# A change to a kernel

A Trainium2 kernel in raw Bass. Each change is traced through the code before it is run; then its result is given, and at the end why.

## The inputs

From the reference program:

~~~python
D_MODEL = 1024
BATCH = 1
SEQ = 256
DEPTH = 2
N_MIXERS = 2
N_DIFF_LAYERS = (DEPTH + 1) // 2
N_NSA_LAYERS = DEPTH // 2
DEEPNORM_ALPHA = (2 * DEPTH) ** 0.25
DEEPNORM_BETA = (8 * DEPTH) ** -0.25
LN_EPS = 1e-5
RMS_EPS = 1e-5
NEG_INF = -1e30
FORCED_SCORE = 1e6
DIFF_HEADS = 8
DIFF_HEAD_DIM = 64
DIFF_V_DIM = 2 * DIFF_HEAD_DIM
DIFF_Q_BLOCK = 128
NSA_HEADS = 16
NSA_GROUPS = 4
NSA_HEAD_DIM = 64
NSA_CMP_LEN = 32
NSA_CMP_STRIDE = 16
NSA_CMP_HIDDEN = 128
NSA_SLC_LEN = 64
NSA_SLC_TOPK = 16
NSA_WINDOW = 512
NSA_Q_BLOCK = 64
FFN_HIDDEN = -(-8 * D_MODEL // (3 * 256)) * 256
kernel_name = 'hybrid_diffattn_nsa_deepnorm_adaln'
~~~

The reference program's inputs, by name, type and shape:

~~~text
x: float32 [1, 256, 1024]
c: float32 [1, 1024]
diff_w_in: float32 [1, 1024, 3072]
diff_w_out: float32 [1, 1024, 1024]
diff_lam_q1: float32 [1, 64]
diff_lam_k1: float32 [1, 64]
diff_lam_q2: float32 [1, 64]
diff_lam_k2: float32 [1, 64]
diff_subln_g: float32 [1, 128]
nsa_w_in: float32 [1, 1024, 2608]
nsa_cmp_pos_k: float32 [1, 32, 64]
nsa_cmp_pos_v: float32 [1, 32, 64]
nsa_cmp_k_w1: float32 [1, 2048, 128]
nsa_cmp_k_w2: float32 [1, 128, 64]
nsa_cmp_v_w1: float32 [1, 2048, 128]
nsa_cmp_v_w2: float32 [1, 128, 64]
nsa_w_out: float32 [1, 1024, 1024]
ada_w: float32 [2, 1024, 6144]
ada_b: float32 [2, 6144]
ln_mix_g: float32 [2, 1024]
ln_mix_b: float32 [2, 1024]
ln_ffn_g: float32 [2, 1024]
ln_ffn_b: float32 [2, 1024]
ffn_w_gu: float32 [2, 1024, 5632]
ffn_w_down: float32 [2, 2816, 1024]
~~~

## The kernel

This version passes the check below. Parts that the changes do not touch are left out, as marked.

~~~python
from contextlib import ExitStack
import concourse.bass as bass
from concourse import mybir
F32 = mybir.dt.float32
F32R = mybir.dt.float32r
ALU = mybir.AluOpType
ACT = mybir.ActivationFunctionType
AX = mybir.AxisListType
P = 128
D = 1024
T = 256
KT = D // P
QT = T // P
HID = 2816
HT = HID // P
HEADS = 8
TILES = 8
N_CMP = 15
BANK = 512
# ... lines 20 to 30 left out
R_V, R_OUT, R_DOWN = 0, (8, 38), (16, 46)
# ... lines 32 to 41 left out
def decoder(nc, col_w, row_w, side_w, ada_bias, cols, xT, x_nat, ln_rows, lam, subln, gate_w, pos, w2, consts, out):
    ctx = ExitStack()
    with ctx:
        def sb(name, shape, dt=F32):
            return ctx.enter_context(nc.sbuf_tensor(name, shape, dt))
        def sem(name):
            return ctx.enter_context(nc.semaphore(name))
# ... lines 49 to 55 left out
        x_sb = sb("x_sb", [P, QT, D])
        xn = sb("xn", [P, QT, D])
# ... lines 58 to 60 left out
        o_hi = sb("o_hi", [P, KT, T], F32R)
        o_lo = sb("o_lo", [P, KT, T], F32R)
# ... lines 63 to 73 left out
        gate_sb = sb("gate_sb", [P, QT * 48])
        gate_wsb = sb("gate_wsb", [P, KT, 48])
        pos_sb = sb("pos_sb", [P, 2, 16])
        w2_sb = sb("w2_sb", [P, 192])
        gel = sb("gel", [P, 2, 4, 16])
        kcb = sb("kcb", [P, 2, 2, 16])
        sc = sb("sc", [P, 512])
# ... lines 81 to 86 left out
        og = sb("og", [P, 8, 64])
        ident = consts_sb[:, 0:128]
# ... lines 89 to 96 left out
        gel_rep = og[:, :, :].rearrange("p a n -> p (a n)").rearrange("p (g n) -> p g n", g=4)
        gate_flat = gate_wsb[:, :, :].rearrange("p k n -> p (k n)")
        vcb = gate_flat[:, 0:256].rearrange("p (g n) -> p g n", g=2)
# ... lines 100 to 106 left out
        vv = kv_sb[:, 1024:2048].rearrange("p (b q n) -> p b q n", b=2, q=2)
        s_nsa = scratch[:, 0:1536].rearrange("p (u b n) -> p u b n", u=2, b=2)
        at_nsa = scratch[:, 1536:3072].rearrange("p (u b n) -> p u b n", u=2, b=2)
# ... lines 110 to 113 left out
        def bank(i, n=1):
            return psum[:, i * BANK:(i + n) * BANK]
        col_loaded = [sem(f"col_loaded{i}") for i in range(COL_RING)]
        row_loaded = [sem(f"row_loaded{i}") for i in range(ROW_RING)]
        side_loaded = [sem(f"side_loaded{i}") for i in range(SIDE_RING)]
        bias_loaded = [sem(f"bias_loaded{i}") for i in range(2)]
        cols_in, xT_in, x_in, consts_in, lnrow_in = (sem(n) for n in ("cols_in", "xT_in", "x_in", "consts_in", "lnrow_in"))
        small_in, masks_in, nsa_small_in = sem("small_in"), sem("masks_in"), sem("nsa_small_in")
        c_ready, zero_ready = sem("c_ready"), sem("zero_ready")
        silu_c = sem("silu_c")
        col_hi_made, col_lo_made, col_used = sem("col_hi_made"), sem("col_lo_made"), sem("col_used")
        row_hi_made, row_lo_made, row_used = sem("row_hi_made"), sem("row_lo_made"), sem("row_used")
        side_used, modrow_made, modT_done, modcol_made = (sem(n) for n in ("side_used", "modrow_made", "modT_done", "modcol_made"))
        gate_spread, gate_made = sem("gate_spread"), sem("gate_made")
        fold_made = sem("fold_made")
        aff_dve, aff_act, h_hi_made, h_made = (sem(n) for n in ("aff_dve", "aff_act", "h_hi_made", "h_made"))
        v_act, v_dve = sem("v_act"), sem("v_dve")
        lam_ready, lam_sum, lam_exp = sem("lam_ready"), sem("lam_sum"), sem("lam_exp")
        qk_made, scored, biased, bias_ready, max_made, exp_made, mixed = (
            sem(n) for n in ("qk_made", "scored", "biased", "bias_ready", "max_made", "exp_made", "mixed"))
        at_done, at_act, pv_done, squared, ms_made, rstd_made, o_made, ot_done, o_hi_made, o_lo_made = (
            sem(n) for n in ("at_done", "at_act", "pv_done", "squared", "ms_made", "rstd_made", "o_made",
                             "ot_done", "o_hi_made", "o_lo_made"))
        y_done, y_read, z_made, var_made, ln_rstd, shift_made, rows0_made, rows1_made, rows1_end_made, xt_done, x_updated, x_scaled = (
            sem(n) for n in ("y_done", "y_read", "z_made", "var_made", "ln_rstd", "shift_made", "rows0_made", "rows1_made", "rows1_end_made", "xt_done", "x_updated", "x_scaled"))
        silu_made, hid_made, act_hi_made, act_lo_made = (sem(n) for n in ("silu_made", "hid_made", "act_hi_made", "act_lo_made"))
        gates_done, gates_exp, gates_made = sem("gates_done"), sem("gates_exp"), sem("gates_made")
        kv_evac, swapped, blk_made = sem("kv_evac"), sem("swapped"), sem("blk_made")
# ... lines 142 to 150 stand in the diff
        out_stored = sem("out_stored")
        def at(base, b):
            return base if b is None else b * LOOP_TILES + base
        def loads(c, ring, b):
            n = 16 * (c // ring + 1)
            return n if b is None else b * (16 * LOOP_TILES // ring) + n
# ... lines 157 to 162 left out
        def _(sp):
            def load_col(c, b=None):
                if c >= COL_RING:
                    sp.wait_ge(col_lo_made, at(c - COL_RING + 1, b))
                src = col_w[c, :, :] if b is None else \
                    col_w[bass.ds(b * LOOP_TILES + c, 1), :, :].rearrange("a p n -> p (a n)")
                sp.dma_start(col_raw[:, c % COL_RING, :], src).then_inc(col_loaded[c % COL_RING], 16)
            def load_row(c, b=None):
                if c >= ROW_RING:
                    sp.wait_ge(row_lo_made, at(c - ROW_RING + 1, b))
                src = row_w[c, :, :] if b is None else \
                    row_w[bass.ds(b * LOOP_TILES + c, 1), :, :].rearrange("a p n -> p (a n)")
                sp.dma_start(row_raw[:, c % ROW_RING, :], src).then_inc(row_loaded[c % ROW_RING], 16)
            def load_side(*chunks):
                for c in chunks:
                    for e in range(12):
                        if c == side(e):
                            if e >= 2:
                                sp.wait_ge(modrow_made, e - 1)
                            sp.dma_start(bias_rows[:, e % 2, :], ada_bias[e, :, :]).then_inc(bias_loaded[e % 2], 16)
                    if c >= SIDE_RING:
                        sp.wait_ge(side_used, c - SIDE_RING + 1)
                    sp.dma_start(side_raw[:, c % SIDE_RING, :], side_w[c, :, :]).then_inc(side_loaded[c % SIDE_RING], 16)
            def load_ln_rows(n):
                sp.dma_start(kv_sb[:, :], ln_rows[n, :].partition_broadcast(P)).then_inc(lnrow_in, 16)
# ... lines 188 to 196 left out
            sp.dma_start(consts_sb[:, P:], consts[:, P:]).then_inc(masks_in, 16)
            sp.dma_start(gate_wsb[:, :, :], gate_w).then_inc(nsa_small_in, 16)
            sp.dma_start(pos_sb[:, :, :], pos).then_inc(nsa_small_in, 16)
            sp.dma_start(w2_sb[:, :], w2).then_inc(nsa_small_in, 16)
            sp.dma_start(x_sb[:, :, :], x_nat).then_inc(x_in, 16)
# ... lines 202 to 215 left out
            for layer in range(2):
# ... lines 217 to 223 left out
                if layer == 0:
                    sp.wait_ge(scored, HEADS)
                else:
                    sp.wait_ge(pv_done, HEADS + TILES)
# ... lines 228 to 243 left out
                sp.wait_ge(x_updated, 4 * layer + 2)
# ... lines 245 to 249 left out
                if layer == 0:
# ... lines 251 to 258 left out
                    for i in range(3):
                        load_row(R_OUT[1] + i)
                    for i in range(4):
                        load_col(C_Q + i)
                    load_side(*range(side(9), side(9) + 4))
                    load_col(C_FFN[1])
                    load_col(C_FFN[1] + 1)
                    load_row(R_OUT[1] + 3)
                    load_side(*range(side(9) + 4, side(10) + 8))
# ... lines 268 to 276 stand in the diff
                nc.tensor.matmul(dst, sh, mh, start=start, stop=False, **kw)
                nc.tensor.matmul(dst, sh, ml, start=False, stop=False, **kw)
                return nc.tensor.matmul(dst, sl, mh, start=False, stop=stop, **kw)
            def col_views(c):
                return (col_hi[:, c % COL_SPLIT, :].rearrange("p (k n) -> p k n", k=KT),
                        col_lo[:, c % COL_SPLIT, :].rearrange("p (k n) -> p k n", k=KT))
            def col_product(c, dst, b=None, stage=None):
# ... lines 284 to 288 left out
                for i, k in order:
                    if stage is not None and i == 0:
                        pe.wait_ge(h_made, 8 * stage + k + 1)
                    last = three(dst[:, 256 * i:256 * i + 256], wh[:, k, 128 * i:128 * i + 128],
                                 wl[:, k, 128 * i:128 * i + 128], h_hi[:, k, :], h_lo[:, k, :],
                                 k == 0 and (stage is None or i == 0), k == KT - 1, skip_group_check=stage is not None)
                last.then_inc(col_used, 1)
            def col_product_natural(c, dst):
                pe.wait_ge(col_lo_made, c + 1)
                wh, wl = col_views(c)
                for q in range(QT):
                    for k in range(KT):
                        last = three(dst[:, 256 * q:256 * q + 256], h_hi[:, k, 128 * q:128 * q + 128],
                                     h_lo[:, k, 128 * q:128 * q + 128], wh[:, k, :], wl[:, k, :], k == 0, k == KT - 1)
                last.then_inc(col_used, 1)
            def row_tile(c, q, j, sh, sl, y0, start, stop, **kw):
                cols = slice(BANK * j, BANK * j + BANK)
# ... lines 306 to 339 left out
            def gate_part(slot, dst, r):
                for i in range(2):
                    j = 2 * r + i
                    last = nc.tensor.matmul(dst[:, 256 * i:256 * i + 256], ident[:, 32 * j:32 * j + 1].broadcast_to([P, P]),
                                            modrow[:, slot, :], start=True, stop=True)
                last.then_inc(gate_spread, 1)
# ... lines 346 to 351 left out
            pe.wait_ge(modrow_made, 1)
            mod_transpose(0, bank(2))
            pe.wait_ge(modrow_made, 2)
# ... lines 355 to 364 left out
            def score(h):
# ... lines 366 to 369 left out
                for q, lo, n in ((0, 0, 128), (1, 128, 256)):
                    for c in range(2):
                        rows = slice(64 * c, 64 * c + 64)
# ... lines 373 to 481 left out
            def ffn(layer):
# ... lines 483 to 506 left out
                pe.wait_ge(modrow_made, 7 if layer == 0 else 12)
# ... lines 508 to 523 left out
                if layer == 0:
                    pe.wait_ge(modrow_made, 8)
# ... lines 526 to 531 left out
            for i in range(6):
# ... lines 533 to 538 left out
                if i == 0:
                    pe.wait_ge(nsa_small_in, 48)
                    for q in range(QT):
# ... lines 542 to 558 left out
            def compressed_scores(pairs):
                pe.wait_ge(qk_made, HEADS + pairs[-1] // 2 + 1)
                for q in range(QT):
                    for t in pairs:
                        o = 256 * q + 32 * t
# ... lines 564 to 589 stand in the diff
                    pe.wait_ge(kv_evac, 6)
                if t >= 1:
                    pe.wait_ge(biased, 4 * HEADS + 8 * t)
                gp = t // 4
                def keys(u, q):
                    rows = slice(64 * u, 64 * u + 64)
                    for s in range(2):
                        if q == 0:
                            dst = bank(5)[:, 256 * u + 128 * s:256 * u + 128 * s + 128]
                        else:
                            dst = bank(6 + u)[:, 256 * s:256 * s + 256]
                        last = nc.tensor.matmul(dst, q_all[rows, t, 128 * q:128 * q + 128],
                                                kk[rows, s, gp, 0:128 * (q + 1)], start=True, stop=True)
# ... lines 603 to 608 left out
            def nsa_transpose(t, u):
                if t == 0 and u == 0:
                    pe.wait_ge(modrow_made, 9)
                    pe.wait_ge(qk_made, HEADS + 4)
                else:
                    pe.wait_ge(at_act, HEADS + 2 * t + u)
                if t == 4 and u == 0:
                    pe.wait_ge(modrow_made, 10)
# ... lines 617 to 667 stand in the diff
                if t == 0 and i == 0:
# ... lines 669 to 681 stand in the diff
                        for q in range(QT):
                            i = 2 * gp + q
# ... lines 684 to 708 stand in the diff
            last_out_products(1)
            pe.wait_ge(gate_made, 6)
            pe.wait_ge(modcol_made, 8)
            transpose_rows(2, 0, 5)
            ffn(1)
        @block.scalar
        def _(act):
            def split_col(c, b=None):
# ... lines 717 to 719 left out
                nc.scalar.activation(col_hi[:, c % COL_SPLIT, :], col_raw[:, c % COL_RING, :], ACT.Copy).then_inc(col_hi_made, 1)
            def split_row(c, b=None):
                act.wait_ge(row_loaded[c % ROW_RING], loads(c, ROW_RING, b))
                if c >= ROW_SPLIT:
                    act.wait_ge(row_used, at(c - ROW_SPLIT + 1, b))
                nc.scalar.activation(row_hi[:, c % ROW_SPLIT, :], row_raw[:, c % ROW_RING, :], ACT.Copy).then_inc(row_hi_made, 1)
            def copy_modcol(n, e, src):
                act.wait_ge(modT_done, n + 1)
                nc.scalar.activation(modcol[:, e, :].rearrange("p (j i) -> p i j", j=4),
                                     src[:, 0:8].rearrange("p (i j) -> p i j", i=2), ACT.Copy).then_inc(modcol_made, 1)
            act.dma_start(cols_sb[:, :, :], cols).then_inc(cols_in, 16)
            act.dma_start(h_f[:, :, :], xT).then_inc(xT_in, 16)
            act.dma_start(ident, consts[:, 0:P]).then_inc(consts_in, 16)
# ... lines 733 to 736 left out
            def input_tiles(stage):
# ... lines 738 to 743 left out
                def affine(k):
                    src = h_f[:, k, :] if stage == 0 else \
                        bank(y0 + 2 * (k // 4), 2).rearrange("p (q n) -> p q n", q=2)[:, :, 128 * (k % 4):128 * (k % 4) + 128]
                    dst = h_f[:, k, :] if stage == 0 else h_f[:, k, :].rearrange("p (q n) -> p q n", q=2)
                    nc.scalar.activation(dst, src, ACT.Identity, scale=fold[:, stage, 0, k:k + 1],
                                         bias=fold[:, stage, 1, k:k + 1]).then_inc(aff_act, 1)
                for k in range(KT):
# ... lines 751 to 754 left out
                    nc.scalar.activation(h_hi[:, k, :], h_f[:, k, :], ACT.Copy).then_inc(h_hi_made, 1)
# ... lines 756 to 765 left out
            nc.scalar.activation(v_sb[:, 0, :], bank(0, 2), ACT.Copy).then_inc(v_act, 1)
            qk_diff = kv_sb[:, 0:1024].rearrange("p (s n) -> p s n", s=2)
            def copy_probs(h):
                act.wait_ge(at_done, h + 1)
                if h >= 2:
                    act.wait_ge(pv_done, h - 1)
                nc.scalar.activation(at_diff[:, h % 2, :], bank(2)[:, 0:384], ACT.Copy).then_inc(at_act, 1)
            def exps(h):
                act.wait_ge(max_made, h + 1)
                for c in range(2):
                    for q, lo, n in ((0, 0, 128), (1, 128, 256)):
                        s = s_diff[:, h % 2, c, lo:lo + n]
                        i = 2 * c + q
                        nc.scalar.activation(s, s, ACT.Exp, scale=SCALE, bias=sml[:, h, 4 + i:5 + i],
                                             accum_out=sml[:, h, 8 + i:9 + i]).then_inc(exp_made, 1)
            def squares(h):
                act.wait_ge(pv_done, h + 1)
# ... lines 783 to 785 left out
            def out_hi(h):
                act.wait_ge(ot_done, h + 1)
                nc.scalar.activation(o_hi[:, h, :], bank(1)[:, 0:256], ACT.Copy).then_inc(o_hi_made, 1)
            for t in range(9):
                if t < HEADS:
# ... lines 791 to 793 left out
                    nc.scalar.activation(qk_diff[:, t % 2, :], bank(4 + t % 2), ACT.Copy).then_inc(qk_made, 1)
# ... lines 795 to 815 left out
            def copy_gate(i, src, r):
                act.wait_ge(gate_spread, i + 1)
                nc.scalar.activation(gate_row[:, BANK * r:BANK * r + BANK], src, ACT.Copy).then_inc(gate_made, 1)
# ... lines 819 to 830 left out
            def ffn(layer):
# ... lines 832 to 837 left out
                def hid_hi(j, b=None):
# ... lines 839 to 841 left out
                    nc.scalar.activation(o_hi[:, j % FFN_SLOTS, :], hid_sb[:, j % 2, :], ACT.Copy).then_inc(act_hi_made, 1)
# ... lines 843 to 881 left out
            for i in range(6):
                act.wait_ge(col_used, C_NSA + i + 1)
                if i < 2:
                    dst = kvc[:, i, :, :].rearrange("p g n -> p (g n)")
                elif i < 4:
                    dst = kk[:, i - 2, :, :].rearrange("p g n -> p (g n)")
                else:
                    dst = vv[:, i - 4, :, :].rearrange("p q n -> p (q n)")
                if i == 2:
                    act.wait_ge(x_updated, 4)
                nc.scalar.activation(dst, bank(2 * (i % 2)), ACT.Copy).then_inc(kv_evac, 1)
                split_col(C_NSA + i + 2)
                if i == 0:
                    act.wait_ge(gates_done, 1)
                    nc.scalar.activation(gate_sb[:, :], bank(5)[:, 0:96], ACT.Exp, scale=-1.0).then_inc(gates_exp, 1)
            act.wait_ge(cmp_zeroed, 1)
            act.wait_ge(side_used, SIDE_W1 + 4)
# ... lines 899 to 905 stand in the diff
                if i < 2:
# ... lines 907 to 912 stand in the diff
                    for s in range(2):
                        x = s_nsa[:, u, s, lo:lo + n]
# ... lines 915 to 925 stand in the diff
                    for u in range(2):
                        act.wait_ge(at_done, HEADS + 2 * (t - 1) + u + 1)
                        if t >= 2:
                            act.wait_ge(pv_done, HEADS + t - 1)
                        nc.scalar.activation(at_nsa[:, u, :, :], bank(1, 2).rearrange("p (s n) -> p s n", s=2)[:, :, 0:384],
# ... lines 931 to 953 stand in the diff
            split_col(C_FFN[1] + 1)
            normalise(2)
            input_tiles(3)
            ffn(1)
            normalise(3)
        @block.vector
        def _(dve):
            own = [0]
            def then(ins):
                own[0] += 1
                ins.then_inc(dve_done, 1)
                dve.wait_ge(dve_done, own[0])
            def split_col(c, b=None):
                dve.wait_ge(col_hi_made, at(c + 1, b))
                nc.vector.tensor_tensor(col_lo[:, c % COL_SPLIT, :], col_raw[:, c % COL_RING, :],
                                        col_hi[:, c % COL_SPLIT, :].bitcast(F32), ALU.subtract).then_inc(col_lo_made, 1)
            def split_row(c, b=None):
                dve.wait_ge(row_hi_made, at(c + 1, b))
                nc.vector.tensor_tensor(row_lo[:, c % ROW_SPLIT, :], row_raw[:, c % ROW_RING, :],
                                        row_hi[:, c % ROW_SPLIT, :].bitcast(F32), ALU.subtract).then_inc(row_lo_made, 1)
            def make_modrow(e, src, slot):
                one = 0.0 if e % 6 in (0, 3) else 1.0
                dve.wait_ge(bias_loaded[e % 2], 16 * (e // 2 + 1))
                dve.wait_ge(side_used, side(e) + 8)
                if e in (4, 6, 8, 9, 10):
                    dve.wait_ge(modT_done, {4: 3, 6: 4, 8: 6, 9: 5, 10: 7}[e])
                if e in (7, 11):
                    dve.wait_ge(gate_spread, {7: 2, 11: 4}[e])
                nc.vector.scalar_tensor_tensor(modrow[:, slot, :], src, one, bias_rows[:, e % 2, :], ALU.add, ALU.add)\
                    .then_inc(modrow_made, 1)
# ... lines 984 to 987 left out
            def make_fold(stage, shift, scale, ncol):
# ... lines 989 to 995 left out
                nc.vector.tensor_tensor(a, g, modcol[:, scale, :], ALU.mult)
                then(nc.vector.tensor_tensor(b, s, modcol[:, scale, :], ALU.mult))
                nc.vector.tensor_tensor(b, b, modcol[:, shift, :], ALU.add).then_inc(fold_made, 1)
            def input_tiles(stage):
# ... lines 1000 to 1006 left out
                def affine(k):
                    src = h_f[:, k, :] if stage == 0 else \
                        bank(y0 + 2 * (k // 4), 2).rearrange("p (q n) -> p q n", q=2)[:, :, 128 * (k % 4):128 * (k % 4) + 128]
                    dst = h_f[:, k, :] if stage == 0 else h_f[:, k, :].rearrange("p (q n) -> p q n", q=2)
                    nc.vector.tensor_scalar(dst, src, fold[:, stage, 0, k:k + 1], fold[:, stage, 1, k:k + 1],
                                            ALU.mult, ALU.add).then_inc(aff_dve, 1)
                affine(0)
                for k in range(KT):
# ... lines 1015 to 1017 left out
                    nc.vector.tensor_tensor(h_lo[:, k, :], h_f[:, k, :], h_hi[:, k, :].bitcast(F32), ALU.subtract)\
                        .then_inc(h_made, 1)
            def norm(n, y0):
                row_end = (R_OUT[0] + 8, R_DOWN[0] + 22, R_OUT[1] + 8, R_DOWN[1] + 22)[n]
                dve.wait_ge(gate_made, 2 * n + 2)
# ... lines 1023 to 1030 stand in the diff
                        dve.wait_ge(y_done, 3 * n + i + 1)
                    else:
                        dve.wait_ge(row_used, row_end)
                    cols = slice(BANK * j, BANK * j + BANK)
                    z = xn[:, q, cols]
                    nc.vector.tensor_tensor(z, bank(y0 + i), gate_row[:, cols], ALU.mult).then_inc(y_read, 1)
                    dve.wait_ge(y_read, 4 * n + i + 1)
                    nc.vector.scalar_tensor_tensor(z, x_sb[:, q, cols], ALPHA, z, ALU.mult, ALU.add).then_inc(z_made, 1)
                    dve.wait_ge(z_made, 4 * n + i + 1)
                    return nc.vector.bn_stats(stats[:, q, 6 * j:6 * j + 6], z)
                def variance(q):
                    st = stats[:, q, :]
                    then(nc.vector.bn_aggr(st[:, 12:14], st[:, 0:12]))
                    nc.vector.tensor_scalar(st[:, 14:15], st[:, 13:14], LN_EPS, None, ALU.add).then_inc(var_made, 1)
                def shift_of(q):
                    st = stats[:, q, :]
                    dve.wait_ge(ln_rstd, 2 * n + q + 1)
                    nc.vector.tensor_scalar(st[:, 16:17], st[:, 12:13], st[:, 15:16], -1.0, ALU.mult, ALU.mult).then_inc(shift_made, 1)
                half_rows(0, 0)
                then(half_rows(0, 1))
# ... lines 1051 to 1053 left out
                then(half_rows(1, 1))
                variance(1)
                if n < 3:
                    shift_of(1)
                    z, st = xn[:, 1, 0:BANK], stats[:, 1, :]
                    nc.vector.tensor_scalar(z, z, st[:, 12:13], st[:, 15:16], ALU.subtract, ALU.mult).then_inc(rows1_made, 1)
# ... lines 1060 to 1062 left out
            nc.vector.tensor_copy(c_rep[:, :, :], silu_sb8[:, :].unsqueeze(2).broadcast_to([P, KT, 32])).then_inc(c_ready, 1)
            nc.vector.memset(kcb[:, :, :, :], 0.0)
            nc.vector.memset(gel[:, :, :, :], 0.0).then_inc(cmp_zeroed, 1)
            dve.wait_ge(small_in, 32)
            then(nc.vector.tensor_tensor(og[:, 0:2, :], lam_sb[:, 0:4:2, :], lam_sb[:, 1:4:2, :], ALU.mult))
            nc.vector.tensor_reduce(lam_sums, og[:, 0:2, :], op=ALU.add, axis=AX.X).then_inc(lam_sum, 1)
# ... lines 1069 to 1086 left out
            def bias_max(h):
# ... lines 1088 to 1091 left out
                for c in range(2):
                    for q, lo, n in ((0, 0, 128), (1, 128, 256)):
                        i = 2 * c + q
                        nc.vector.tensor_tensor_reduce(out=s_diff[:, h % 2, c, lo:lo + n], in0=bank(6 + c)[:, lo:lo + n],
                                                       in1=bias_t[:, h % 2, lo:lo + n], scale=1.0, scalar=FAR_BELOW,
                                                       op0=ALU.add, op1=ALU.max, accum_out=sml[:, h, i:i + 1]).then_inc(biased, 1)
                dve.wait_ge(biased, 4 * h + 4)
                nc.vector.tensor_scalar(sml[:, h, 4:8], sml[:, h, 0:4], -SCALE, None, ALU.mult).then_inc(max_made, 1)
            def mix(h):
                s = sml[:, h, :]
                dve.wait_ge(exp_made, 4 * h + 4)
# ... lines 1103 to 1109 left out
            def normalise(h):
                s = sml[:, h, :]
                dve.wait_ge(squared, 2 * h + 2)
                nc.vector.tensor_scalar(s[:, 20:22], s[:, 18:20], 1.0 / P, RMS_EPS, ALU.mult, ALU.add).then_inc(ms_made, 1)
# ... lines 1114 to 1202 left out
            def make_blocks(v):
                for par in range(2):
                    rows = slice(64 * par, 64 * par + 64)
                    for u in range(2):
                        src = (kvc if u == par else kvs)[rows, v, :, :]
                        for gp in range(2):
                            win = src[:, gp, :]
                            o = (v * 4 + 2 * gp + u) * 240
                            dst = blk[rows, o:o + 240].rearrange("p (n l) -> p n l", l=16)
# ... lines 1212 to 1214 left out
                            nc.vector.tensor_tensor(dst[:, :, 0:8], lo_half, pb[:, 0:8].unsqueeze(1).broadcast_to([64, N_CMP, 8]), ALU.add)
                            last = nc.vector.tensor_tensor(dst[:, :, 8:16], hi_half, pb[:, 8:16].unsqueeze(1).broadcast_to([64, N_CMP, 8]), ALU.add)
# ... lines 1217 to 1219 left out
            for c in range(6):
                if c == 2:
                    make_modrow(8, bank(1)[:, 0:256], 1)
                if c == 1:
                    dve.wait_ge(gates_exp, 1)
                    then(nc.vector.tensor_scalar(gate_sb[:, :], gate_sb[:, :], 1.0, None, ALU.add))
                    nc.vector.reciprocal(gate_sb[:, :], gate_sb[:, :]).then_inc(gates_made, 1)
# ... lines 1227 to 1232 left out
            dve.wait_ge(gelu_made, 2)
            nc.vector.tensor_copy(gel_rep.rearrange("p g (r n) -> p g r n", r=8),
                                  gel[:, 1, :, :].unsqueeze(2).broadcast_to([P, 4, 8, 16])).then_inc(gel_spread, 1)
            split_col(C_Q + 2)
            dve.wait_ge(w2_done, 1)
            for u in range(2):
                rows = slice(64 * u, 64 * u + 64)
                nc.vector.tensor_copy(kcb[rows, :, u, :], bank(3)[rows, 128:192].rearrange("p (g u n) -> p g u n", g=2, u=2)[:, :, u, :])
            nc.vector.tensor_tensor(vcb.rearrange("p g (u d) -> p g u d", u=2),
                                    bank(3)[:, 192:448].rearrange("p (g u d) -> p g u d", g=2, u=2),
# ... lines 1243 to 1249 stand in the diff
                if t >= 1:
                    dve.wait_ge(at_done, HEADS + 2 * (t - 1) + u + 1)
                for q, lo, n in ((0, 0, 128), (1, 128, 256)):
                    for s in range(2):
                        i = (2 * u + q) * 2 + s
                        src = bank(5)[:, 256 * u + 128 * s:256 * u + 128 * s + 128] if q == 0 else bank(6 + u)[:, 256 * s:256 * s + 256]
                        nc.vector.tensor_tensor_reduce(out=s_nsa[:, u, s, lo:lo + n], in0=src, in1=bias_t[:, u, lo:lo + n],
                                                       scale=1.0, scalar=FAR_BELOW, op0=ALU.add, op1=ALU.max,
                                                       accum_out=sml[:, t, i:i + 1]).then_inc(biased, 1)
# ... lines 1259 to 1291 stand in the diff
                    nsa_bias_max(t, 0)
                if t == 4:
# ... lines 1294 to 1299 stand in the diff
                    then(nc.vector.tensor_reduce(smc[:, 0, :], s3, op=ALU.max, axis=AX.X))
                    nc.vector.tensor_tensor(s3, s3, smc[:, 0, :].unsqueeze(2).broadcast_to([P, 32, 16]), ALU.subtract).then_inc(c_biased, 1)
                    dve.wait_ge(c_exp, 1)
                    then(nc.vector.tensor_reduce(smc[:, 1, :], s3, op=ALU.add, axis=AX.X))
                    then(nc.vector.reciprocal(smc[:, 2, :], smc[:, 1, :]))
                    g = gate_sb[:, :].rearrange("p (q s h) -> p q s h", q=2, s=3)[:, :, 0, :]
                    then(nc.vector.tensor_tensor(smc[:, 3, :].rearrange("p (q h) -> p q h", q=2),
                                                 smc[:, 2, :].rearrange("p (q h) -> p q h", q=2), g, ALU.mult))
                    then(nc.vector.scalar_tensor_tensor(sc[:, :], dist_c, -1.0e29, sc[:, :], ALU.is_gt, ALU.mult))
# ... lines 1309 to 1323 stand in the diff
            split_col(C_FFN[1] + 1)
            norm(2, 4)
            input_tiles(3)
            ffn(1)
            norm(3, 0)
            def last_rows_part(q, lo, n):
                z, st = xn[:, q, lo:lo + n], stats[:, q, :]
                then(nc.vector.scalar_tensor_tensor(z, z, st[:, 12:13], kv_sb[:, lo:lo + n], ALU.subtract, ALU.mult))
                dve.wait_ge(ln_rstd, 7 + q)
                nc.vector.scalar_tensor_tensor(x_sb[:, q, lo:lo + n], z, st[:, 15:16], kv_sb[:, D + lo:D + lo + n], ALU.mult, ALU.add)\
# ... lines 1334 to 1340 stand in the diff
            def then(ins):
                own[0] += 1
                ins.then_inc(pool_done, 1)
                pool.wait_ge(pool_done, own[0])
            pool.dma_start(lam_sb.rearrange("p a n -> p (a n)"), lam[0, :].partition_broadcast(P)).then_inc(small_in, 16)
            pool.dma_start(subln_sb, subln[0, :].partition_broadcast(P)).then_inc(small_in, 16)
            nc.gpsimd.memset(zeros[:, :].bitcast(F32), 0.0).then_inc(zero_ready, 1)
            then(nc.gpsimd.memset(half[:, :], -0.5))
            pool.wait_ge(masks_in, 16)
            def bias(slot, slope, n):
                nc.gpsimd.tensor_scalar(bias_t[:, slot, :], dist, slope / SCALE, 1.0, ALU.mult, ALU.mult).then_inc(bias_ready, 1)
            def rstd(dst, src):
                return nc.gpsimd.tensor_tensor(dst, src, half[:, :].broadcast_to([P, dst.shape[1]]), ALU.pow)
# ... lines 1354 to 1364 left out
            def norm(n):
                for q in range(QT):
# ... lines 1367 to 1369 left out
                for q in range(QT if n < 3 else 1):
# ... lines 1371 to 1373 left out
                    lo = 0 if n < 3 else BANK
                    x = x_sb[:, q, lo:D]
                    nc.gpsimd.tensor_tensor(x, xn[:, q, lo:D], kv_sb[:, lo:D], ALU.mult).then_inc(x_scaled, 1)
                    pool.wait_ge(x_scaled, 2 * n + q + 1)
                    nc.gpsimd.tensor_tensor(x, x, kv_sb[:, D + lo:2 * D], ALU.add).then_inc(x_updated, 1)
# ... lines 1379 to 1393 left out
def kernel(x, c, diff_w_in, diff_w_out, diff_lam_q1, diff_lam_k1, diff_lam_q2, diff_lam_k2, diff_subln_g,
# ... lines 1395 to 1401 left out
    def pairs(w, blocks):
        cols = np.concatenate([w[:, a:a + n] for a, n in blocks], axis=1)
# ... lines 1404 to 1424 left out
    cols = np.stack([column(arr(c)[0])] + [column(v) for pair in norms for v in pair], axis=1)
# ... lines 1426 to 1458 left out
~~~

## The check

Each version is built for the chip and then run in the instruction-level simulator with its race detector on. The run must end, and the outputs must be finite and agree with the reference within bounds. A version can fail by a data race, a semaphore race, a deadlock, NaN or inf, wrong values, a read of memory that it has not written, or a refusal by the build. The simulator fills memory that was never written with NaN and refuses most reads of bytes that still belong to an earlier tile.

## Change 1, to the kernel above

~~~diff
--- before.py
+++ after.py
@@ -142,9 +142,9 @@
         last_rows = sem("last_rows")
         cmp_zeroed, gelu_made, gel_spread, w2_done, cmp_evac = (
             sem(n) for n in ("cmp_zeroed", "gelu_made", "gel_spread", "w2_done", "cmp_evac"))
-        c_scored, c_biased, c_exp, c_made, c_tr, c_evac, c_out, c_added = (
-            sem(n) for n in ("c_scored", "c_biased", "c_exp", "c_made", "c_tr", "c_evac", "c_out", "c_added"))
-        vcp_made = sem("vcp_made")
+        c_scored, c_biased, c_exp, c_made, c_tr, c_evac = (
+            sem(n) for n in ("c_scored", "c_biased", "c_exp", "c_made", "c_tr", "c_evac"))
+        p_scaled = sem("p_scaled")
         first_scored = sem("first_scored")
         dve_done = sem("dve_done")
         pool_done = sem("pool_done")
@@ -268,9 +268,10 @@
             sp.wait_ge(last_rows, 1)
             sp.wait_ge(x_updated, 7)
             sp.dma_start(out[0, :, :], x_sb[:, 0, :]).then_inc(out_stored, 16)
-            sp.wait_ge(last_rows, 2)
-            sp.dma_start(out[1, :, :], x_sb[:, 1, :]).then_inc(out_stored, 16)
-            sp.wait_ge(out_stored, 32)
+            for i, cols in enumerate((slice(0, BANK), slice(BANK, D))):
+                sp.wait_ge(last_rows, 2 + i)
+                sp.dma_start(out[1, :, cols], x_sb[:, 1, cols]).then_inc(out_stored, 16)
+            sp.wait_ge(out_stored, 48)
         @block.tensor
         def _(pe):
             def three(dst, sh, sl, mh, ml, start, stop, **kw):
@@ -564,26 +565,25 @@
                         last = nc.tensor.matmul(bank(0)[:, o:o + 32], q_all[:, t, 128 * q:128 * q + 128],
                                                 kcb[:, t // 4, :, :].rearrange("p u n -> p (u n)"), start=True, stop=True)
                 return last
-            for i in range(4):
+            def query_product(i):
                 if i == 1:
                     pe.wait_ge(kv_evac, 6)
                 if i >= 2:
                     pe.wait_ge(qk_made, HEADS + i - 1)
                 col_product(C_Q + i, bank(4 - 2 * (i % 2)))
-                if i == 1:
-                    pe.wait_ge(gelu_made, 2)
-                    nc.tensor.matmul(bank(3)[:, 128:192], w2_sb[:, 0:128], gel[:, 0, :, :].rearrange("p g n -> p (g n)"),
-                                     start=True, stop=True)
-                    pe.wait_ge(gel_spread, 1)
-                    for g in range(4):
-                        last = nc.tensor.matmul(bank(3)[:, 192 + 64 * g:256 + 64 * g], gel_rep[:, g, :],
-                                                w2_sb[:, 128:192], start=True, stop=True)
-                    last.then_inc(w2_done, 1)
-                if i == 2:
-                    pe.wait_ge(cmp_evac, 1)
-                    compressed_scores((0, 1, 2, 3))
-                if i == 3:
-                    compressed_scores((4, 5))
+            query_product(0)
+            query_product(1)
+            pe.wait_ge(gelu_made, 2)
+            nc.tensor.matmul(bank(3)[:, 128:192], w2_sb[:, 0:128], gel[:, 0, :, :].rearrange("p g n -> p (g n)"),
+                             start=True, stop=True)
+            pe.wait_ge(gel_spread, 1)
+            for g in range(4):
+                last = nc.tensor.matmul(bank(3)[:, 192 + 64 * g:256 + 64 * g], gel_rep[:, g, :],
+                                        w2_sb[:, 128:192], start=True, stop=True)
+            last.then_inc(w2_done, 1)
+            query_product(2)
+            pe.wait_ge(cmp_evac, 1)
+            compressed_scores((0, 1, 2, 3))
             def nsa_score(t):
                 pe.wait_ge(qk_made, HEADS + t // 2 + 1)
                 if t == 0:
@@ -617,51 +617,30 @@
                     mod_transpose(0, bank(1)[:, 384:392])
                 if t == 4 and u == 1:
                     pe.wait_ge(modcol_made, 7)
-                pe.wait_ge(exp_made, 4 * HEADS + 8 * t + 4 * u + 4)
+                pe.wait_ge(p_scaled, 2 * t + u + 1)
                 for s in range(2):
                     for i in range(3):
                         last = nc.tensor.transpose(bank(1 + s)[:, 128 * i:128 * i + 128],
                                                    s_nsa[:, u, s, 128 * i:128 * i + 128], ident)
                 last.then_inc(at_done, 1)
-            def nsa_weigh(t, u):
-                if u == 0:
-                    if t >= 1:
-                        pe.wait_ge(o_made, HEADS + t)
-                    else:
-                        pe.wait_ge(cmp_evac, 1)
-                pe.wait_ge(at_act, HEADS + 2 * t + u + 1)
-                cols = slice(64 * (2 * (t // 4) + u), 64 * (2 * (t // 4) + u) + 64)
-                for q in range(QT):
-                    for s in range(2):
-                        o = 64 * ((2 * u + q) * 2 + s)
-                        dst = bank(3)[:, o:o + 64]
-                        if q == 0:
-                            last = nc.tensor.matmul(dst, at_nsa[:, u, s, 0:128], vv[:, s, 0, cols], start=True, stop=True)
-                        else:
-                            nc.tensor.matmul(dst, at_nsa[:, u, s, 128:256], vv[:, s, 0, cols], start=True, stop=False)
-                            last = nc.tensor.matmul(dst, at_nsa[:, u, s, 256:384], vv[:, s, 1, cols], start=False, stop=True)
-                if u == 1:
-                    last.then_inc(pv_done, 1)
-            def compressed_out(t):
+            def nsa_weigh(t):
+                if t >= 1:
+                    pe.wait_ge(o_lo_made, HEADS + t)
+                pe.wait_ge(at_act, HEADS + 2 * t + 2)
+                for s in range(2):
+                    for k in range(2):
+                        lo, n = ((0, 256), (256, 128))[k]
+                        for u in range(2):
+                            cols = slice(64 * (2 * (t // 4) + u), 64 * (2 * (t // 4) + u) + 64)
+                            nc.tensor.matmul(bank(3)[64 * u:64 * u + 64, 256 - n:256], vv[:, s, k, cols],
+                                             at_nsa[:, u, s, lo:lo + n], start=(s == 0 and k == 0), stop=False,
+                                             tile_position=(0, 64 * u), skip_group_check=True)
                 if t == 0:
                     pe.wait_ge(c_evac, 1)
-                else:
-                    pe.wait_ge(c_added, t)
-                if t >= 2:
-                    pe.wait_ge(o_lo_made, HEADS + t - 1)
                 rows = slice(32 * (t % 4), 32 * (t % 4) + 32)
-                for q in range(QT):
-                    o = 128 * (2 * (t // 4) + q)
-                    last = nc.tensor.matmul(bank(0)[:, 128 * q:128 * q + 128], sc[rows, o:o + 128], vcb[rows, t // 4, :],
-                                            start=True, stop=True, tile_position=(32 * (t % 4), 0))
-                last.then_inc(c_out, 1)
-            def nsa_transpose_out(t):
-                pe.wait_ge(c_added, t + 1)
-                if t == TILES - 1:
-                    pe.wait_ge(o_lo_made, HEADS + t)
-                for q in range(QT):
-                    last = nc.tensor.transpose(bank(0)[:, 256 + 128 * q:384 + 128 * q], xn[:, q, P * t:P * t + P], ident)
-                last.then_inc(ot_done, 1)
+                nc.tensor.matmul(bank(3)[:, 0:256], vcb[rows, t // 4, :], sc[rows, 256 * (t // 4):256 * (t // 4) + 256],
+                                 start=False, stop=True, tile_position=(32 * (t % 4), 0), skip_group_check=True)\
+                    .then_inc(pv_done, 1)
             def nsa_ada(t, i):
                 if t == 4 and i == 0:
                     pe.wait_ge(modrow_made, 10)
@@ -669,13 +648,20 @@
                     pe.wait_ge(qk_made, HEADS + 3)
                 ada_chunk(9 + t // 4, 2 * (t % 4) + i, bank(4)[:, 0:256])
             nsa_score(0)
+            query_product(3)
+            compressed_scores((4, 5))
             compressed_scores((6, 7)).then_inc(c_scored, 1)
             nsa_ada(0, 0)
             nsa_ada(0, 1)
             for t in range(1, TILES + 1):
+                if t < TILES:
+                    nsa_ada(t, 0)
                 nsa_transpose(t - 1, 0)
                 if t < TILES:
                     nsa_score(t)
+                nsa_transpose(t - 1, 1)
+                if t < TILES:
+                    nsa_ada(t, 1)
                 if t == 1:
                     pe.wait_ge(c_made, 1)
                     for gp in range(2):
@@ -684,25 +670,16 @@
                             o = 256 * q + 128 * gp
                             last = nc.tensor.transpose(bank(0)[:, 128 * i:128 * i + 128], sc[:, o:o + 128], ident)
                     last.then_inc(c_tr, 1)
-                nsa_transpose(t - 1, 1)
-                if t < TILES:
-                    nsa_ada(t, 0)
-                nsa_weigh(t - 1, 0)
-                if t < TILES:
-                    nsa_ada(t, 1)
-                nsa_weigh(t - 1, 1)
-                compressed_out(t - 1)
-                if t >= 2:
-                    nsa_transpose_out(t - 2)
-            pe.wait_ge(at_act, HEADS + 2 * TILES)
-            pe.wait_ge(modrow_made, 11)
-            gate_part(1, bank(2), 0)
+                if t == TILES:
+                    pe.wait_ge(at_act, HEADS + 2 * TILES)
+                    pe.wait_ge(modrow_made, 11)
+                    gate_part(1, bank(2), 0)
+                nsa_weigh(t - 1)
             out_product(1, 0)
             mod_transpose(0, bank(1))
             out_product(1, 1)
             out_product(1, 2)
             out_product(1, 3)
-            nsa_transpose_out(TILES - 1)
             out_product(1, 4)
             pe.wait_ge(gate_made, 5)
             gate_part(1, bank(2), 1)
@@ -899,7 +876,7 @@
             for v in range(2):
                 nc.scalar.activation(gel[:, v, :, 0:N_CMP], bank(3)[:, 64 * v:64 * v + 60].rearrange("p (g n) -> p g n", g=4),
                                      ACT.Gelu_apprx_tanh).then_inc(gelu_made, 1)
-            for i in range(4):
+            def copy_queries(i):
                 act.wait_ge(col_used, C_Q + i + 1)
                 nc.scalar.activation(q_all[:, 2 * i:2 * i + 2, :].rearrange("p t n -> p (t n)"), bank(4 - 2 * (i % 2)), ACT.Copy)\
                     .then_inc(qk_made, 1)
@@ -907,6 +884,8 @@
                     split_col(C_Q + i + 2)
                 else:
                     split_row(R_OUT[1] + i - 2)
+            for i in range(3):
+                copy_queries(i)
             def nsa_exps(t, u):
                 act.wait_ge(max_made, HEADS + 2 * t + u + 1)
                 for q, lo, n in ((0, 0, 128), (1, 128, 256)):
@@ -915,11 +894,9 @@
                         i = (2 * u + q) * 2 + s
                         nc.scalar.activation(x, x, ACT.Exp, scale=SCALE, bias=sml[:, t, 8 + i:9 + i],
                                              accum_out=sml[:, t, 16 + i:17 + i]).then_inc(exp_made, 1)
-            def nsa_out_hi(t):
-                act.wait_ge(ot_done, HEADS + t + 1)
-                nc.scalar.activation(o_hi[:, t, :], bank(0)[:, 256:512], ACT.Copy).then_inc(o_hi_made, 1)
             for t in range(TILES + 1):
                 if t == 1:
+                    copy_queries(3)
                     act.wait_ge(c_biased, 1)
                     nc.scalar.activation(sc[:, :], sc[:, :], ACT.Exp, scale=SCALE).then_inc(c_exp, 1)
                 if t >= 1:
@@ -931,23 +908,24 @@
                                              ACT.Copy).then_inc(at_act, 1)
                         if t == 5 and u == 0:
                             copy_modcol(6, 9, bank(1)[:, 384:392])
-                        if t == 1 and u == 0:
-                            act.wait_ge(c_tr, 1)
-                            nc.scalar.activation(sc[:, :], bank(0), ACT.Copy).then_inc(c_evac, 1)
                 if t < TILES:
                     nsa_exps(t, 0)
+                if t == 1:
+                    act.wait_ge(c_tr, 1)
+                    nc.scalar.activation(sc[:, :], bank(0), ACT.Copy).then_inc(c_evac, 1)
+                if t < TILES:
                     nsa_exps(t, 1)
                 if t == 2:
                     split_row(R_OUT[1] + t)
-                if t >= 2:
-                    nsa_out_hi(t - 2)
+                if t >= 1:
+                    act.wait_ge(pv_done, HEADS + t)
+                    nc.scalar.activation(o_hi[:, t - 1, :], bank(3)[:, 0:256], ACT.Copy).then_inc(o_hi_made, 1)
             split_row(R_OUT[1] + 3)
             copy_gate(4, bank(2), 0)
             copy_modcol(7, 10, bank(1))
             split_row(R_OUT[1] + 4)
             split_col(C_FFN[1])
             split_row(R_OUT[1] + 5)
-            nsa_out_hi(7)
             split_row(R_OUT[1] + 6)
             split_row(R_OUT[1] + 7)
             copy_gate(5, bank(2), 1)
@@ -1023,8 +1001,8 @@
                 dve.wait_ge(x_in, 16)
                 if n >= 1:
                     dve.wait_ge(x_updated, 2 * n)
-                if n in (0, 2):
-                    dve.wait_ge(ot_done, HEADS * (n // 2 + 1))
+                if n == 0:
+                    dve.wait_ge(pv_done, HEADS)
                 def half_rows(q, j):
                     i = 2 * q + j
                     if i < 3:
@@ -1243,7 +1221,6 @@
                                     own_half.unsqueeze(1).unsqueeze(3).broadcast_to([P, 2, 2, 64]), ALU.mult).then_inc(cmp_evac, 1)
             split_col(C_Q + 3)
             split_row(R_OUT[1])
-            split_row(R_OUT[1] + 1)
             def nsa_bias_max(t, u):
                 dve.wait_ge(scored, HEADS + t + 1)
                 dve.wait_ge(bias_ready, HEADS + 2 * t + u + 1)
@@ -1259,33 +1236,19 @@
                 dve.wait_ge(biased, 4 * HEADS + 8 * t + 4 * u + 4)
                 nc.vector.tensor_scalar(sml[:, t, 8 + 4 * u:12 + 4 * u], sml[:, t, 4 * u:4 * u + 4], -SCALE, None, ALU.mult)\
                     .then_inc(max_made, 1)
-            def nsa_out_lo(t):
-                dve.wait_ge(o_hi_made, HEADS + t + 1)
-                nc.vector.tensor_tensor(o_lo[:, t, :], bank(0)[:, 256:512], o_hi[:, t, :].bitcast(F32), ALU.subtract)\
-                    .then_inc(o_lo_made, 1)
-            def combine(t):
+            def scale_probs(t, u):
                 s = sml[:, t, :]
-                dve.wait_ge(exp_made, 4 * HEADS + 8 * t + 8)
-                then(nc.vector.reciprocal(s[:, 24:32], s[:, 16:24]))
-                for u in range(2):
-                    g = gate_sb[:, :].rearrange("p (q s h) -> p q s h", q=2, s=3)[:, :, 1:3, 2 * t + u]
-                    last = nc.vector.tensor_tensor(s[:, 32 + 4 * u:36 + 4 * u].rearrange("p (q s) -> p q s", q=2),
-                                                   s[:, 24 + 4 * u:28 + 4 * u].rearrange("p (q s) -> p q s", q=2), g, ALU.mult)
-                then(last)
-                dve.wait_ge(pv_done, HEADS + t + 1)
-                nc.vector.tensor_tensor(og[:, :, :], bank(3).rearrange("p (i d) -> p i d", i=8),
-                                        s[:, 32:40].unsqueeze(2).broadcast_to([P, 8, 64]), ALU.mult).then_inc(o_made, 1)
-                dve.wait_ge(o_made, HEADS + t + 1)
-                o4 = og[:, :, :].rearrange("p (u q s) d -> p u q s d", u=2, q=2)
-                for q in range(QT):
-                    last = nc.vector.tensor_tensor(xn[:, q, P * t:P * t + P].rearrange("p (u d) -> p u d", u=2),
-                                                   o4[:, :, q, 0, :], o4[:, :, q, 1, :], ALU.add)
-                then(last)
-                if t >= 1:
-                    nsa_out_lo(t - 1)
-                dve.wait_ge(c_out, t + 1)
-                o = xn[:, :, P * t:P * t + P]
-                nc.vector.tensor_tensor(o, bank(0)[:, 0:256].rearrange("p (q n) -> p q n", q=2), o, ALU.add).then_inc(c_added, 1)
+                dve.wait_ge(exp_made, 4 * HEADS + 8 * t + 4 * u + 4)
+                then(nc.vector.reciprocal(s[:, 24 + 4 * u:28 + 4 * u], s[:, 16 + 4 * u:20 + 4 * u]))
+                g = gate_sb[:, :].rearrange("p (q s h) -> p q s h", q=2, s=3)[:, :, 1:3, 2 * t + u]
+                then(nc.vector.tensor_tensor(s[:, 32 + 4 * u:36 + 4 * u].rearrange("p (q s) -> p q s", q=2),
+                                             s[:, 24 + 4 * u:28 + 4 * u].rearrange("p (q s) -> p q s", q=2), g, ALU.mult))
+                for q, lo, n in ((0, 0, 128), (1, 128, 256)):
+                    for b in range(2):
+                        i = 32 + 4 * u + 2 * q + b
+                        p = s_nsa[:, u, b, lo:lo + n]
+                        last = nc.vector.tensor_scalar(p, p, s[:, i:i + 1], None, ALU.mult)
+                last.then_inc(p_scaled, 1)
             s3 = sc[:, :].rearrange("p (h n) -> p h n", n=16)
             for t in range(TILES + 1):
                 if t < TILES:
@@ -1294,6 +1257,8 @@
                     make_modrow(9, bank(4)[:, 0:256], 0)
                 if t < TILES:
                     nsa_bias_max(t, 1)
+                    scale_probs(t, 0)
+                    scale_probs(t, 1)
                 if t == 0:
                     dve.wait_ge(c_scored, 1)
                     then(nc.vector.tensor_tensor(sc[:, :], bank(0), dist_c, ALU.add))
@@ -1309,15 +1274,16 @@
                     nc.vector.tensor_tensor(s3, s3, smc[:, 3, :].unsqueeze(2).broadcast_to([P, 32, 16]), ALU.mult).then_inc(c_made, 1)
                 if t == TILES:
                     make_modrow(10, bank(4)[:, 0:256], 0)
+                if t in (1, 2):
+                    split_row(R_OUT[1] + t)
                 if t >= 1:
-                    combine(t - 1)
-                if t == 2:
-                    split_row(R_OUT[1] + t)
+                    dve.wait_ge(o_hi_made, HEADS + t)
+                    nc.vector.tensor_tensor(o_lo[:, t - 1, :], bank(3)[:, 0:256], o_hi[:, t - 1, :].bitcast(F32), ALU.subtract)\
+                        .then_inc(o_lo_made, 1)
             split_row(R_OUT[1] + 3)
             split_row(R_OUT[1] + 4)
             split_col(C_FFN[1])
             split_row(R_OUT[1] + 5)
-            nsa_out_lo(7)
             make_fold(3, 9, 10, 8)
             split_row(R_OUT[1] + 6)
             split_row(R_OUT[1] + 7)
@@ -1334,7 +1300,8 @@
                     .then_inc(last_rows, 1)
             dve.wait_ge(lnrow_in, 64)
             last_rows_part(0, 0, BANK)
-            last_rows_part(1, 0, D)
+            last_rows_part(1, 0, BANK)
+            last_rows_part(1, BANK, BANK)
         @block.gpsimd
         def _(pool):
             own = [0]
~~~

### Trace

1. Hunks in the diff's order.
   - Semaphores `c_out`, `c_added`, `vcp_made` go; `p_scaled` comes.
   - SP: row half 1 of `out` is stored in two pieces; `last_rows` 2 and 3, `out_stored` 48.
   - PE: the query loop becomes `query_product(i)`; `query_product(3)` and `compressed_scores((4, 5))` move behind `nsa_score(0)`.
   - PE: `nsa_transpose` waits on `p_scaled`; `nsa_weigh(t)` yields a transposed output in bank 3 and includes the compressed branch; `nsa_transpose_out` is gone.
   - PE loop: `nsa_ada(t, 0)` goes to the head of the trip, `nsa_ada(t, 1)` behind the second transpose; the gate part goes inside.
   - ACT: `copy_queries(3)` at t = 1, `c_evac` between the two `nsa_exps`, `o_hi` from bank 3.
   - `norm`: the `ot_done` wait becomes `pv_done` for n = 0 only.
   - DVE: `combine` becomes `scale_probs`; `split_row(R_OUT[1] + 1)` moves into the loop; `o_lo` reads bank 3.
   - DVE tail: `last_rows_part(1, ...)` is split in two.

2. Output store. `last_rows` counts 1 for row 0 and then 2 and 3 for the two halves of row 1. SP waits for 2, then 3, and stores the matching columns. Three DMAs of 16 give 48, which is the last wait.

3. Query products. Are banks 2 and 4 free? `query_product(3)` writes bank 2 after `qk_made` HEADS+2, the copy of query 1. `nsa_ada(0, 0)` writes bank 4 after HEADS+3, the copy of query 2. The first `nsa_transpose` writes bank 2 after HEADS+4. Each use has its wait.

4. Does moving `copy_queries(3)` block the start? `compressed_scores((6, 7))` needs HEADS+4. ACT gets there after `nsa_exps(0, 0)` and `(0, 1)`, which need `max_made`, which needs `scored` HEADS+1 from `nsa_score(0)`, already issued. DVE does both `scale_probs(0, u)` before waiting on `c_scored`. No cycle forms at this point.

5. Weighing, by shape. `at_nsa[:, u, s, 0:256]` holds key block 0 for queries 0–255, and 256:384 holds key block 1 for queries 128–255. The outputs are columns 0:256 and 128:256 (`256 - n:256`), with `vv[:, s, k, cols]` as the matching key block. The operands have K = 128 and M = 64 at partitions 64u, so `tile_position=(0, 64 * u)` fits. `start` is set once per half, in disjoint quadrants, so neither clears the other's bits; the Trainium skill's PSUM page says the clearing is per bank and written quadrant. The compressed matmul then adds over all 128 partitions, whose columns 0:256 are all written.

6. Scaling index. `nsa_exps` puts sums at 16 + 4u + 2q + s; `scale_probs` inverts four at 16 + 4u, multiplies by gates ordered (q, s), and reads 32 + 4u + 2q + b. They agree. The normalisation now precedes the transpose, which `p_scaled` 2t+u+1 guards.

7. Bank 3 reuse. `nsa_weigh(t)` waits `o_lo_made` HEADS+t, that is, DVE's reading of trip t-1, which itself follows ACT's read through `o_hi_made`. For t = 0, the removed `cmp_evac` wait is replaced by the one before `compressed_scores((0, 1, 2, 3))`, earlier on the same PE queue.

8. `norm`: the removed `ot_done` protected `xn`, which layer 1 no longer fills. For n = 0, `half_rows` still waits `y_done` before the first z write, and PE matmuls complete in program order, so earlier PE reads of `xn` lie behind it.

9. Loop trip t = 1. PE: `nsa_ada(1, 0)` (no modrow wait), `nsa_transpose(0, 0)` on `p_scaled` 1, `nsa_score(1)`, `nsa_transpose(0, 1)`, `nsa_ada(1, 1)`, the `c_tr` transposes after `c_made`, then `nsa_weigh(0)`. ACT: query copy, `c_exp`, two at-copies, `nsa_exps(1, 0)`, `c_tr` wait, `nsa_exps(1, 1)`, `o_hi`. DVE: `nsa_bias_max(1, 0)` on `scored` HEADS+2. All of it is reachable. `split_row(R_OUT[1] + 1)` follows ACT's in `copy_queries(3)`. The ring sizes are left out, but the later side loads can only wait for this split, which trip 1 reaches.

10. Trip t = 4, the one in which `nsa_ada` has a modrow wait. Does `nsa_ada` at the head of the trip still find its bank free? It says `if t == 4 and i == 0: pe.wait_ge(modrow_made, 10)`. The counts: `nsa_transpose(0, 0)` waits 9, which `make_modrow(8, ...)` in the earlier six-column loop satisfies. The tenth increment is therefore `make_modrow(9, bank(4)[:, 0:256], 0)`.

11. Where does DVE issue that? In its loop, trip 4, the text is `nsa_bias_max(t, 0)`, then `if t == 4:` and `make_modrow(9, ...)`. So DVE must finish `nsa_bias_max(4, 0)` first. Its opening line is `dve.wait_ge(scored, HEADS + t + 1)`, HEADS+5.

12. Who raises `scored` to HEADS+5? One increment per `nsa_score(t)`: t = 0..3 give HEADS+4, and the fifth is `nsa_score(4)`. The increment itself is in left-out lines, but the per-trip wait fixes the count. In the new PE trip 4 the order is `nsa_ada(4, 0)`, `nsa_transpose(3, 0)`, `nsa_score(4)`. PE thus stands at `modrow_made` 10 with `nsa_score(4)` behind it.

13. Closing the cycle: PE waits for DVE's `make_modrow(9)`; DVE waits in `nsa_bias_max(4, 0)` for PE's `nsa_score(4)`. Each engine's waits sit in its own instruction stream, so neither can go past. Before the change, `nsa_score(t)` preceded `nsa_ada(t, 0)` in the trip, so `scored` HEADS+5 came first. Could another `modrow_made` increment release PE? `make_modrow(10)` is at t = TILES, later still on DVE. None remains.

14. Other places, briefly. `nsa_transpose(4, 0)` also waits for modrow 10, but in trip 5. At t = TILES `gate_part` waits `at_act` and modrow 11; DVE reaches `make_modrow(10)` in trip 8 without needing a new score. `copy_modcol(6, ...)` at t = 5 is consistent with that.

15. Ranking: nothing printed fails in trips 0–3. The wait cycle at t = 4 does not depend on timing and stops PE and DVE on every schedule. The forecast is a deadlock, met before any output is written.

Verdict before the run: it deadlocks (chance of passing: 3 in 100).

### Result

The version deadlocked.

~~~text
DeadlockException: Deadlock detected!
simulate(): machine quiescent with 13 timeline(s) still parked — deadlock:
  Core 0: PE waits for DVE, DVE waits for PE.
  The program has branches, so an instruction said to be still to come may never run.
  Core 0: PE is stuck at I-3297 (EventSemaphore, just before kernel.py:332): modrow_made (Sem130) is 9 and must be >= 10. DVE I-6139 (TensorScalarPtr, kernel.py:960) would add 1, but comes 11 instructions after I-6129, where DVE is stuck; 2 more instructions would add to it.
  Core 0: DVE is stuck at I-6129 (EventSemaphore, just before kernel.py:1233): scored (Sem146) is 12 and must be >= 13. PE I-3320 (Matmult, kernel.py:601) would add 1, but comes 20 instructions after I-3297, w
~~~

## Trying a fix

Steps 10 to 13 found it: PE parked at `modrow_made` 9 of 10 is `nsa_ada(4, 0)`, DVE parked at `scored` 12 of 13 is `nsa_bias_max(4, 0)`. Issuing `make_modrow(9, ...)` first cures it and leaves `nsa_ada` at the trip's head.

~~~diff
--- before.py
+++ after.py
@@ -1252,8 +1252,8 @@
             s3 = sc[:, :].rearrange("p (h n) -> p h n", n=16)
             for t in range(TILES + 1):
+                if t == 4:
+                    make_modrow(9, bank(4)[:, 0:256], 0)
                 if t < TILES:
                     nsa_bias_max(t, 0)
-                if t == 4:
-                    make_modrow(9, bank(4)[:, 0:256], 0)
                 if t < TILES:
                     nsa_bias_max(t, 1)
~~~

`make_modrow(9, ...)` needs the eight chunks that PE finishes with `nsa_ada(3, 1)`, and `modT_done` 5, below the 6 that `make_modrow(8, ...)` already awaited. DVE's trip 3 ends behind `nsa_weigh(2)`, which follows `nsa_ada(3, 1)`, so no new wait on PE arises. The order of `modrow_made` increments is unchanged. The remaining risk is a second fault in trips 5 to 8, the tail or the values, which the deadlock hid; a pass is likely. Chance of passing: 85 in 100.

The patched version passed the check.

The pass confirms that the wait cycle is gone and that the trips and tail behind it run with right values in the simulator; the patched version was not run on a chip. The patch cures the fault and leaves `nsa_ada(t, 0)` at the head of every trip. It gives up one order: in trip 4 `nsa_bias_max(4, 0)` now follows `make_modrow(9, ...)`. Moving only PE's `nsa_ada(4, 0)` behind `nsa_score(4)` is another place to mend.

## Why change 1 failed

The deciding rule comes from the code: a stream cannot pass its own wait, so when the increment that each of two streams waits for stands behind the other's wait, neither can go on. In the passing kernel `nsa_score(t)` came before `nsa_ada(t, 0)` on PE, and that order protected the two waits. A chip would hang as well; the Trainium skill's page on debugging hangs names unsatisfiable semaphore waits as a cause.

The trace in hindsight. The forecast was right, and steps 10 to 13, which decide the case, hold. Step 12 inferred the increment of `scored` because its line is left out; the message confirms it with I-3320. The remark on side loads in step 9 rested on left-out lines, and its "only" is too strong: the printed `load_side` also waits on `side_used` and, where `c == side(e)` and `e >= 2`, on `modrow_made`. The patched version keeps the new bank 3 accumulation, the probability scaling and the split store, so the simulator raised nothing against steps 2 to 9; that settles nothing about a chip. In step 8, "which layer 1 no longer fills" is true only of the attention's output: `norm(2, 4)` and `norm(3, 0)` still write `z` into `xn`, and PE's reads of `xn` in layer 0 stand in left-out lines. The trace named no second fault, and the run showed none.

To carry over. When a block with a semaphore wait is moved ahead of another block on the same engine, take each wait in it, those that only some trips meet included, find which instruction raises that value, and check that nothing ahead of it in its own stream needs, directly or through another engine, the block just overtaken.
